# Offset starting counts for the selection, recurrence and store semaphores, and a peeled, reordered query-projection loop on the scalar engine

A Trainium2 kernel in raw Bass, reviewed for correctness before it was run.

## The reference

~~~python
import math
import jax, jax.numpy as jnp
from jax import lax
import numpy as np
D_MODEL = 1024
BATCH = 1
SEQ = 1024
DEPTH = 1
DEC_BATCH = 1
DEC_SEQ = 64
PAST_LEN = 512
CHUNK = 64
Q_BLOCK = 128
D_LRU = 1024
N_LRU_HEADS = 8
LRU_HEAD = D_LRU // N_LRU_HEADS
CONV_W = 4
LRU_C = 8.0
N_HEADS = 8
N_KV_HEADS = 2
HEAD_DIM = 128
GROUP = N_HEADS // N_KV_HEADS
D_ATT = N_HEADS * HEAD_DIM
KV_DIM = N_KV_HEADS * HEAD_DIM
N_IDX_HEADS = 8
IDX_DIM = 64
TOPK_MAX = 256
D_MIX = D_LRU + D_ATT
IN_SPLITS = (D_LRU, D_LRU, D_ATT, KV_DIM, KV_DIM, D_ATT, N_IDX_HEADS * IDX_DIM, IDX_DIM, N_IDX_HEADS)
IN_OFFSETS = (1024, 2048, 3072, 3328, 3584, 4608, 5120, 5184)
D_IN = 5192
EPS = 1e-6
kernel_name = "hybrid_rglru_dsa_stream_step"
def rms_norm(x, g):
    xf = x.astype(jnp.float32)
    y = xf * lax.rsqrt(jnp.mean(xf * xf, axis=-1, keepdims=True) + EPS)
    return (y * g.astype(jnp.float32)).astype(x.dtype)
def causal_conv(u, buf, w, b):
    T = u.shape[1]
    up = jnp.concatenate([buf.astype(u.dtype), u], axis=1)
    y = b
    for j in range(CONV_W):
        y = y + up[:, j:j + T] * w[j]
    return y, up[:, -(CONV_W - 1):]
def _lru_combine(left, right):
    a1, b1 = left
    a2, b2 = right
    return a1 * a2, a2 * b1 + b2
def rg_lru(u, h0, w_r, b_r, w_i, b_i, lam, reset_first):
    B, T, _ = u.shape
    uf = u.astype(jnp.float32)
    uh = uf.reshape(B, T, N_LRU_HEADS, LRU_HEAD)
    r = jax.nn.sigmoid(jnp.einsum('bthi,hij->bthj', uh, w_r.astype(jnp.float32)) + b_r.astype(jnp.float32)).reshape(B, T, D_LRU)
    gi = jax.nn.sigmoid(jnp.einsum('bthi,hij->bthj', uh, w_i.astype(jnp.float32)) + b_i.astype(jnp.float32)).reshape(B, T, D_LRU)
    log_a = -LRU_C * r * jax.nn.softplus(-lam.astype(jnp.float32))
    a = jnp.exp(log_a)
    mult = jnp.sqrt(-jnp.expm1(2.0 * log_a))
    if reset_first:
        mult = mult.at[:, 0].set(1.0)
    bterm = mult * gi * uf
    a_cum, b_cum = lax.associative_scan(_lru_combine, (a, bterm), axis=1)
    h = b_cum + a_cum * h0.astype(jnp.float32)[:, None]
    return h, h[:, -1]
def dsa_block(q, iq, iw, q_pos, k_all, v_all, ik_all, topk):
    B, Tq = q.shape[0], q.shape[1]
    L = k_all.shape[1]
    neg = jnp.finfo(jnp.float32).min
    key_pos = jnp.arange(L)
    adm = (key_pos[None, :] // CHUNK) <= (q_pos[:, None] // CHUNK)
    s = jnp.einsum('bthd,bsd->bths', iq.astype(jnp.float32), ik_all.astype(jnp.float32))
    score = jnp.einsum('bths,bth->bts', jax.nn.relu(s), iw.astype(jnp.float32))
    score = jnp.where(adm[None], score, neg)
    _, idx = lax.top_k(score, topk)
    valid = (idx // CHUNK) <= (q_pos[None, :, None] // CHUNK)
    kg = jax.vmap(lambda kk, ii: kk[ii])(k_all, idx)
    vg = jax.vmap(lambda vv, ii: vv[ii])(v_all, idx)
    qg = q.reshape(B, Tq, N_KV_HEADS, GROUP, HEAD_DIM).astype(jnp.float32)
    logits = jnp.einsum('bthgd,btkhd->bthgk', qg, kg.astype(jnp.float32)) * (HEAD_DIM ** -0.5)
    logits = jnp.where(valid[:, :, None, None, :], logits, neg)
    p = jax.nn.softmax(logits, axis=-1)
    o = jnp.einsum('bthgk,btkhd->bthgd', p, vg.astype(jnp.float32))
    return o.reshape(B, Tq, D_ATT)
def layer(x, c, conv_buf, h0, k_past, v_past, ik_past, pos0, reset_first,
          w_mod, b_mod, g_norm, w_in, conv_w, conv_b, w_r, b_r, w_i, b_i,
          lru_lambda, g_a, g_b, w_out):
    B, T, _ = x.shape
    dt = x.dtype
    mod = jax.nn.silu(c) @ w_mod + b_mod
    shift, scale, gate = jnp.split(mod, 3, axis=-1)
    hn = rms_norm(x, g_norm) * (1.0 + scale[:, None]) + shift[:, None]
    u = hn @ w_in
    xa, za, q, k, v, zb, iq, ik, iw = jnp.split(u, IN_OFFSETS, axis=-1)
    xa_c, conv_new = causal_conv(xa, conv_buf, conv_w, conv_b)
    h, h_last = rg_lru(xa_c, h0, w_r, b_r, w_i, b_i, lru_lambda, reset_first)
    ya = rms_norm(h.astype(dt), g_a) * jax.nn.silu(za)
    q = q.reshape(B, T, N_HEADS, HEAD_DIM)
    k = k.reshape(B, T, N_KV_HEADS, HEAD_DIM)
    v = v.reshape(B, T, N_KV_HEADS, HEAD_DIM)
    iq = iq.reshape(B, T, N_IDX_HEADS, IDX_DIM)
    iw = iw * ((N_IDX_HEADS * IDX_DIM) ** -0.5)
    k_all = jnp.concatenate([k_past.astype(dt), k], axis=1)
    v_all = jnp.concatenate([v_past.astype(dt), v], axis=1)
    ik_all = jnp.concatenate([ik_past.astype(dt), ik], axis=1)
    L = k_all.shape[1]
    topk = min(TOPK_MAX, L // 4)
    q_pos = pos0 + jnp.arange(T)
    if T >= Q_BLOCK and T % Q_BLOCK == 0:
        nblk = T // Q_BLOCK
        def to_blocks(a):
            return jnp.moveaxis(a.reshape((B, nblk, Q_BLOCK) + a.shape[2:]), 1, 0)
        ob = lax.map(lambda a: dsa_block(a[0], a[1], a[2], a[3], k_all, v_all, ik_all, topk),
                     (to_blocks(q), to_blocks(iq), to_blocks(iw), q_pos.reshape(nblk, Q_BLOCK)))
        ob = jnp.moveaxis(ob, 0, 1).reshape(B, T, D_ATT)
    else:
        ob = dsa_block(q, iq, iw, q_pos, k_all, v_all, ik_all, topk)
    yb = rms_norm(ob.astype(dt), g_b) * jax.nn.silu(zb)
    y = jnp.concatenate([ya, yb], axis=-1) @ w_out
    x_out = x + gate[:, None] * y
    return x_out, k, v, ik, h_last.astype(dt), conv_new
def setup_inputs(seed: int = 0) -> dict:
    key = jax.random.key(seed)
    ks = jax.random.split(key, 24)
    f32 = jnp.float32
    nrm = lambda k, s, sc: jax.random.normal(k, s, f32) * sc
    u = jax.random.uniform(ks[20], (DEPTH, D_LRU), f32, 0.9, 0.999)
    p = u ** (1.0 / LRU_C)
    lru_lambda = jnp.log(p) - jnp.log1p(-p)
    return {
        "x_prompt": nrm(ks[0], (BATCH, SEQ, D_MODEL), 1.0),
        "x_sample": nrm(ks[1], (DEC_BATCH, DEC_SEQ, D_MODEL), 1.0),
        "c_prompt": nrm(ks[2], (BATCH, D_MODEL), 1.0),
        "c_sample": nrm(ks[3], (DEC_BATCH, D_MODEL), 1.0),
        "cache_k": nrm(ks[4], (DEPTH, DEC_BATCH, PAST_LEN, N_KV_HEADS, HEAD_DIM), 1.0),
        "cache_v": nrm(ks[5], (DEPTH, DEC_BATCH, PAST_LEN, N_KV_HEADS, HEAD_DIM), 1.0),
        "cache_idx_k": nrm(ks[6], (DEPTH, DEC_BATCH, PAST_LEN, IDX_DIM), 1.0),
        "state_lru_h": nrm(ks[7], (DEPTH, DEC_BATCH, D_LRU), 0.5),
        "state_conv": nrm(ks[8], (DEPTH, DEC_BATCH, CONV_W - 1, D_LRU), 1.0),
        "w_mod": nrm(ks[9], (DEPTH, D_MODEL, 3 * D_MODEL), 0.5 * D_MODEL ** -0.5),
        "b_mod": nrm(ks[10], (DEPTH, 3 * D_MODEL), 0.02),
        "g_norm": 1.0 + nrm(ks[11], (DEPTH, D_MODEL), 0.02),
        "w_in": nrm(ks[12], (DEPTH, D_MODEL, D_IN), D_MODEL ** -0.5),
        "conv_w": nrm(ks[13], (DEPTH, CONV_W, D_LRU), CONV_W ** -0.5),
        "conv_b": nrm(ks[14], (DEPTH, D_LRU), 0.02),
        "w_r": nrm(ks[15], (DEPTH, N_LRU_HEADS, LRU_HEAD, LRU_HEAD), LRU_HEAD ** -0.5),
        "b_r": nrm(ks[16], (DEPTH, N_LRU_HEADS, LRU_HEAD), 0.02),
        "w_i": nrm(ks[17], (DEPTH, N_LRU_HEADS, LRU_HEAD, LRU_HEAD), LRU_HEAD ** -0.5),
        "b_i": nrm(ks[18], (DEPTH, N_LRU_HEADS, LRU_HEAD), 0.02),
        "lru_lambda": lru_lambda,
        "g_a": 1.0 + nrm(ks[19], (DEPTH, D_LRU), 0.02),
        "g_b": 1.0 + nrm(ks[21], (DEPTH, D_ATT), 0.02),
        "w_out": nrm(ks[22], (DEPTH, D_MIX, D_MODEL), D_MIX ** -0.5),
        "g_final": 1.0 + nrm(ks[23], (D_MODEL,), 0.02),
    }
def reference(x_prompt, x_sample, c_prompt, c_sample, cache_k, cache_v, cache_idx_k,
              state_lru_h, state_conv, w_mod, b_mod, g_norm, w_in, conv_w, conv_b,
              w_r, b_r, w_i, b_i, lru_lambda, g_a, g_b, w_out, g_final):
    dt = x_prompt.dtype
    Bp = x_prompt.shape[0]
    past_len = cache_k.shape[2]
    xp, xs = x_prompt, x_sample
    kp_l, vp_l, ikp_l, hp_l, cp_l = [], [], [], [], []
    ks_l, vs_l, iks_l, hs_l, cs_l = [], [], [], [], []
    for l in range(DEPTH):
        w = (w_mod[l], b_mod[l], g_norm[l], w_in[l], conv_w[l], conv_b[l], w_r[l], b_r[l],
             w_i[l], b_i[l], lru_lambda[l], g_a[l], g_b[l], w_out[l])
        xp, kp, vp, ikp, hp, cp = layer(
            xp, c_prompt,
            jnp.zeros((Bp, CONV_W - 1, D_LRU), dt), jnp.zeros((Bp, D_LRU), dt),
            jnp.zeros((Bp, 0, N_KV_HEADS, HEAD_DIM), dt), jnp.zeros((Bp, 0, N_KV_HEADS, HEAD_DIM), dt),
            jnp.zeros((Bp, 0, IDX_DIM), dt), 0, True, *w)
        xs, ks_, vs, iks, hs, cs = layer(
            xs, c_sample, state_conv[l], state_lru_h[l], cache_k[l], cache_v[l], cache_idx_k[l],
            past_len, False, *w)
        kp_l.append(kp); vp_l.append(vp); ikp_l.append(ikp); hp_l.append(hp); cp_l.append(cp)
        ks_l.append(ks_); vs_l.append(vs); iks_l.append(iks); hs_l.append(hs); cs_l.append(cs)
    y_prompt = rms_norm(xp, g_final)
    y_sample = rms_norm(xs, g_final)
    return (y_prompt, y_sample,
            jnp.stack(kp_l), jnp.stack(vp_l), jnp.stack(ikp_l), jnp.stack(hp_l), jnp.stack(cp_l),
            jnp.stack(ks_l), jnp.stack(vs_l), jnp.stack(iks_l), jnp.stack(hs_l), jnp.stack(cs_l))
_drawn_inputs = setup_inputs
def setup_inputs(seed=0):
    import zlib
    import numpy as np
    out = dict(_drawn_inputs(seed))
    spreads = {}
    factors = {'g_norm': 2.771, 'b_r': 8.0, 'b_i': 7.042, 'g_a': 8.0, 'g_b': 8.0, 'g_final': 2.902}
    for name, (base, spread) in spreads.items():
        noise = np.random.default_rng([zlib.crc32(name.encode()), seed]).standard_normal(out[name].shape)
        drawn = base * np.exp(spread * noise) if base else spread * noise
        out[name] = __import__('jax').numpy.asarray(drawn.astype(out[name].dtype))
    for name, factor in factors.items():
        out[name] = (out[name] * factor).astype(out[name].dtype)
    return out
~~~

## The kernel before

This version passed the check below.

Parts that the change does not touch are left out, as marked.

~~~python
import concourse.bass as bass
import concourse.mybir as mybir
import numpy as np
from concourse.alu_op_type import AluOpType as ALU
F32 = mybir.dt.float32
F32R = mybir.dt.float32r
BF16 = mybir.dt.bfloat16
ACT = mybir.ActivationFunctionType
AX = mybir.AxisListType
P = 128
D = 1024
KT = D // P
T_PROMPT = 1024
T_SAMPLE = 64
S0 = T_PROMPT + 4
TP = S0 + T_SAMPLE
NCH = 3
CH = TP // NCH
CHUNK = 64
PAST = 512
NKEY = T_PROMPT + PAST + T_SAMPLE
NH, NKV, GROUP = 8, 2, 4
IDX = 64
TOPK_P, TOPK_S = 256, 144
EPS = 1e-6
NEG = -3.4028234663852886e38
TAKEN = -3.0e38
BIAS = -1.0e30
SM_SCALE = P ** -0.5
IW_SCALE = (NH * IDX) ** -0.5
NT = 9
ROUND_ONE_TILES = (7, 6, 5, 4, 3, 2)
XA, ZA, QQ, KK, VV, ZB, IQ, IK = 0, 1024, 2048, 3072, 3328, 3584, 4608, 5120
V_SHIFT, V_SCALE, V_GATE, V_GN, V_CW, V_CB, V_LAM, V_BR, V_BI, V_GA, V_GB, V_H0, V_SC, V_DECAY, NVEC = (
    0, 8, 16, 24, 32, 64, 72, 80, 88, 96, 104, 112, 120, 144, 160)
J_IQ, J_Q, J_K, J_V, J_LRU, J_ZB, J_END = 1, 5, 13, 15, 17, 33, 41
S_LRU, S_ZB = 17, 49
SETS_PER_STEP = 4
# ... lines 39 to 53 left out
SCORES = score_at(NT - 1) + PAST + T_SAMPLE
BIASES = bias_at(NT - 1) + PAST + T_SAMPLE
INDEX_TILES = (7, 6, 5, 4, 3, 2, 8)
INDEX_UNITS = [(i, h, p) for i in INDEX_TILES for h in range(NH) for p in range(len(pieces_of(i)))]
PASSES = [(i, g) for i in (0, 1, 8, 2, 3, 4, 5, 6, 7) for g in range(NKV)]
# ... lines 59 to 61 left out
def attention_order():
    steps = [("head", u) for u in range(GROUP)] + [("turn", 0)]
    x = 0
    for a, (i, g) in enumerate(PASSES):
# ... lines 66 to 69 left out
        for t in range(kts):
            last = t == kts - 1
            if last:
                steps += heads
                heads = []
            if more or not last:
                steps.append(("turn", x + 1))
            steps.append(("mix", x))
# ... lines 78 to 82 left out
TURNS = [(a, t) for a, (i, g) in enumerate(PASSES) for t in range(len(key_tiles(i)))]
SHARED_ROUNDS = TOPK_S // 8
Q_ROUNDS = 13
TOPK_ROUNDS = TOPK_P // 8
EARLY = (5, 4, 3, 2)
LATE = ((7, 6), (7, 6))
PER_STEP = 2 * (len(EARLY) + sum(len(tiles) for tiles in LATE))
def build(nc, a):
    def sem(name):
        return nc.alloc_semaphore(name)
# ... lines 93 to 126 left out
    best = keep.take("best", [P, 7, 8], F32)
    held = soft[:, 0, 0:1]
    lasts = keep.take("lasts", [P, 8, 8], F32)
    lasts_t = keep.take("lasts_t", [64, P], F32)
# ... lines 131 to 145 left out
    zs = Zone(zone_s)
    stage = zs.take("stage", [P, 2, TP], F32)
    zone_x = zs.end
    z = Zone(zone_x)
# ... lines 150 to 223 left out
    ps = nc.alloc_psum_tensor("ps", [P, 8, 512], F32)
    q_s = nc.dram_tensor("q_scratch", [NH, P, TP], F32, kind="Internal").ap()
    k_s = nc.dram_tensor("k_scratch", [NKV, P, TP], F32, kind="Internal").ap()
    zb_s = nc.dram_tensor("zb_scratch", [NH, P, TP], F32, kind="Internal").ap()
    y_s = nc.dram_tensor("y_scratch", [2, KT, P, TP], F32, kind="Internal").ap()
# ... lines 229 to 277 left out
    masked = sem("masked")
    select = sem("select")
    staged = [sem(f"staged_out{i}") for i in range(2)]
    kv_t = sem("kv_t")
    kv_read = sem("kv_read")
# ... lines 283 to 297 left out
    mult_done = sem("mult_done")
    lru = sem("lru")
    hsq_step = sem("hsq_step")
    ya_out = sem("ya_out")
    zb_scaled = sem("zb_scaled")
    lasts_ready = sem("lasts_ready")
# ... lines 304 to 363 left out
    with block:
        @block.sync
        def _(sp):
            def load_w(j, col, width=P):
                if not isinstance(j, int) or j >= 2:
                    sp.wait_ge(w_lo_done, j - 1)
                slot = load_w.slot
# ... lines 371 to 405 left out
            sp.dma_start(a["ik_sample"].rearrange("l b t d -> (l b t) d"),
                         ikw_rows[0:T_SAMPLE, 8, 0:IDX]).then_inc(ik_out, 16)
            load_w(J_Q, QQ)
            load_w(J_Q + 1, QQ + P)
            def store_q(j, head, slot):
                sp.wait_ge(set_read, 3 * j + 3)
                sp.dma_start(q_s[bass.ds(head, 1)].rearrange("h p t -> (h p) t"), stage[:, slot, :]).then_inc(staged[slot], 16)
            with sp.Fori(0, 4) as i:
                for u in range(2):
                    load_w(i * 2 + (J_Q + 2 + u), i * (2 * P) + (QQ + P * (2 + u)))
                    store_q(i * 2 + (J_Q + u), i * 2 + u, (J_Q + u) % 2)
            kv_dst = []
            for n, which in ((0, "k"), (0, "v")):
# ... lines 419 to 421 left out
            for m in range(4):
                j = J_K + m
                if m < 2:
                    load_w(j + 2, KK + P * (m + 2))
                    sp.wait_ge(set_read, 3 * j + 3)
                    sp.dma_start(k_s[m], stage[:, j % 2, :]).then_inc(staged[j % 2], 16)
                else:
                    load_w(j + 2, XA if m == 2 else ZA)
                if m >= 1:
                    sp.wait_ge(kv_read, 3 * m)
                    sp.dma_start(kv_dst[m - 1][0], kv_rows[:, (m - 1) % 2, 0:8, :]).then_inc(kv_out[(m - 1) % 2], 16)
                    sp.dma_start(kv_dst[m - 1][1], kv_rows[0:T_SAMPLE, (m - 1) % 2, 8, :]).then_inc(kv_out[(m - 1) % 2], 16)
            def load_gates(i):
                sp.dma_start(gw_raw[:, 0, :], a["w_r"][0, bass.ds(i, 1)].rearrange("h i j -> (h i) j")).then_inc(gw_in, 16)
                sp.dma_start(gw_raw[:, 1, :], a["w_i"][0, bass.ds(i, 1)].rearrange("h i j -> (h i) j")).then_inc(gw_in, 16)
            sp.wait_ge(index_added, len(INDEX_UNITS))
            sp.wait_ge(ik_out, 32)
            load_gates(0)
            sp.wait_ge(kv_read, 12)
            sp.dma_start(kv_dst[3][0], kv_rows[:, 1, 0:8, :]).then_inc(kv_out[1], 16)
            sp.dma_start(kv_dst[3][1], kv_rows[0:T_SAMPLE, 1, 8, :]).then_inc(kv_out[1], 16)
            def load_gate_block(i):
                if not isinstance(i, int) or i > 0:
                    sp.wait_ge(gate_ready, i)
                sp.dma_start(wg_raw[:, :, :], w_mod[:, :, bass.ds(i * P + 2 * D, P)]).then_inc(wg_in, 16)
            def store_ya(i):
                sp.wait_ge(lru, i * 7 + 7)
                sp.dma_start(y_s[0, bass.ds(i, 1)].rearrange("h p t -> (h p) t"), y_a[:, :]).then_inc(ya_out, 16)
            load_gate_block(0)
            load_w(J_LRU + 2, XA + P)
            load_w(J_LRU + 3, ZA + P)
            def lru_step(i, col_xa, col_za):
                load_w(i * 2 + (J_LRU + 4), col_xa)
                load_w(i * 2 + (J_LRU + 5), col_za)
                sp.wait_ge(gw_lo_done, i + 1)
                load_gates(i + 1)
                load_gate_block(i + 1)
                store_ya(i)
            with sp.Fori(0, 6) as i:
                lru_step(i, i * P + (XA + 2 * P), i * P + (ZA + 2 * P))
            lru_step(6, ZB, ZB + P)
            load_w(J_ZB + 2, ZB + 2 * P)
            load_w(J_ZB + 3, ZB + 3 * P)
            def store_zb(m):
                slot = (J_ZB + m) % 2
                sp.wait_ge(zb_scaled, m + 1)
                sp.dma_start(zb_s[m], stage[:, slot, :]).then_inc(staged[slot], 16)
            def load_keys():
                sp.wait_ge(v_lo_done, 2)
                for g in range(NKV):
                    sp.dma_start(k_raw[:, g, 0:T_PROMPT], k_s[g, :, 0:T_PROMPT]).then_inc(k_in, 16)
                    sp.dma_start(k_raw[:, g, T_PROMPT + PAST:], k_s[g, :, S0:]).then_inc(k_in, 16)
            def load_values():
                sp.wait_ge(ya_out, 128)
                sp.wait_ge(hsq_step, 17)
                sp.wait_ge(lru, 56)
                sp.wait_ge(gate_ready, KT)
                sp.wait_ge(kv_out[0], 64)
                sp.wait_ge(kv_out[1], 64)
                sp.dma_start(v_raw[:, 0:8, :], a["v_prompt"].rearrange(
                    "l b (s p) g d -> p (l b s) (g d)", p=P)).then_inc(v_in, 16)
                sp.dma_start(v_raw[:, 8:12, :], a["cache_v"].rearrange(
                    "l b (s p) g d -> p (l b s) (g d)", p=P)).then_inc(v_in, 16)
                sp.dma_start(v_raw[0:T_SAMPLE, 12, :], a["v_sample"].rearrange(
                    "l b t g d -> (l b t) (g d)")).then_inc(v_in, 16)
                sp.dma_start(cache_k_rows[:, :, :], a["cache_k"].rearrange(
                    "l b (s p) g d -> p (l b s) (g d)", p=P)).then_inc(ck_in, 16)
            load_w(J_ZB + 4, ZB + 4 * P)
            store_zb(0)
            store_ya(7)
            load_values()
            for m in range(1, 4):
                load_w(J_ZB + 4 + m, ZB + (4 + m) * P)
# ... lines 495 to 511 left out
            def load_q(p_):
                i, g = PASSES[p_]
                t0, rows_ = tile_at(i)
                if p_ == 0:
                    sp.wait_ge(k_lo_done, 1)
                    for s in range(2):
                        sp.wait_ge(staged[s], 16 * 4)
                if p_ >= 2:
                    sp.wait_ge(q_lo_done, p_ - 1)
# ... lines 521 to 523 left out
            def load_zb(p_):
                i, g = PASSES[p_]
                t0, rows_ = tile_at(i)
                if p_ == 0:
                    for s in range(2):
                        sp.wait_ge(staged[s], 16 * 9)
                if p_ >= 2:
                    sp.wait_ge(yb_done, p_ - 1)
# ... lines 532 to 554 left out
                load_wo(k)
            sp.dma_start(gf_rows[:, :], a["g_final"].rearrange("(b d) -> b d", b=1).broadcast_to([P, D])).then_inc(gf_in, 16)
            def load_y(e):
                t, half = e // 2, e % 2
                t0, rows_ = tile_at(t)
                if e >= 2:
                    sp.wait_ge(y_lo_done, e - 1)
                sp.dma_start(y_raw[:, e % 2, :, 0:rows_], y_s[half, :, :, t0:t0 + rows_].rearrange("k p t -> p k t")).then_inc(y_in[e % 2], 16)
            def load_x(t):
                rows_ = tile_at(t)[1]
                if t >= 2:
                    sp.wait_ge(out_step, 4 * (t - 1))
                sp.dma_start(x_res[0:rows_, t % 2, :], row_slice(x_rows, t)).then_inc(xres_in[t % 2], 16)
            def store_y(t):
                rows_ = tile_at(t)[1]
                sp.wait_ge(fin_done, t + 1)
                sp.dma_start(row_slice(y_rows, t), y_fin[0:rows_, t % 2, :]).then_inc(y_out[t % 2], 16)
            sp.wait_ge(ya_out, 128)
            sp.wait_ge(yb_out, 16 * len(PASSES))
            sp.wait_ge(osum, 3 * len(PASSES) + 1)
            sp.wait_ge(mixed, len(TURNS))
            for e in range(2):
                load_y(e)
            load_x(0)
            load_x(1)
            for t in range(NT):
                if t + 1 < NT:
                    load_y(2 * t + 2)
                    load_y(2 * t + 3)
                if 2 <= t + 1 < NT:
                    load_x(t + 1)
                store_y(t)
            sp.wait_ge(ik_out, 32)
            sp.wait_ge(kv_out[0], 64)
            sp.wait_ge(kv_out[1], 64)
# ... lines 590 to 593 left out
        def _(pool):
# ... lines 595 to 600 left out
            pool.memset(hsq[:, :], 0.0).then_inc(hsq_step, 1)
            def split_w(j, slot, width=P):
                pool.wait_ge(w_hi_done, j + 1)
                pool.tensor_tensor(w_lo[:, slot, :, 0:width], w_raw[:, slot, :, 0:width],
                                   f32(w_hi[:, slot, :, 0:width]), ALU.subtract).then_inc(w_lo_done, 1)
            split_w(0, 0, 72)
            for j in range(1, J_Q + 2):
                split_w(j, j % 2)
            with pool.Fori(0, 4) as i:
                for u in range(2):
                    split_w(i * 2 + (J_Q + 2 + u), (J_Q + u) % 2)
            for j in range(J_K + 2, J_LRU + 2):
                split_w(j, j % 2)
            def split_gates(i):
                pool.wait_ge(gw_hi_done, i + 1)
                pool.tensor_tensor(gw_lo[:, :, :], gw_raw[:, :, :], f32(gw_hi[:, :, :]), ALU.subtract).then_inc(gw_lo_done, 1)
            def split_conv(i):
                pool.wait_ge(conv_hi_done, i + 1)
                pool.tensor_tensor(conv_lo[:, :], conv[:, :], f32(conv_hi[:, :]), ALU.subtract).then_inc(conv_lo_done, 1)
            def gate_conv(i):
                pool.wait_ge(set_read, i * 12 + (3 * S_LRU + 15))
                pool.tensor_tensor(gate_i[:, :], gate_i[:, :], conv[:, :], ALU.mult).then_inc(gated_u, 1)
            def square_hidden(i):
                pool.wait_ge(lru, i * 7 + 5)
                pool.tensor_tensor(mult[:, :], hidden[:, :], hidden[:, :], ALU.mult).then_inc(hsq_step, 1)
                pool.wait_ge(hsq_step, i * 2 + 2)
                pool.tensor_tensor(hsq[:, :], hsq[:, :], mult[:, :], ALU.add).then_inc(hsq_step, 1)
            split_gates(0)
            split_w(J_LRU + 2, J_LRU % 2)
            split_conv(0)
            split_w(J_LRU + 3, (J_LRU + 1) % 2)
            split_w(J_LRU + 4, J_LRU % 2)
            with pool.Fori(0, 7) as i:
                gate_conv(i)
                split_gates(i + 1)
                split_w(i * 2 + (J_LRU + 5), (J_LRU + 1) % 2)
                split_conv(i + 1)
                square_hidden(i)
                split_w(i * 2 + (J_LRU + 6), J_LRU % 2)
            def scale_zb(m):
                slot = (J_ZB + m) % 2
                pool.wait_ge(set_read, 3 * (S_ZB + m) + 3 if m else 3 * (S_ZB - 2) + 3)
                pool.tensor_tensor(stage[:, slot, :], stage[:, slot, :],
                                   vec[:, V_GB + m:V_GB + m + 1].broadcast_to([P, TP]), ALU.mult).then_inc(zb_scaled, 1)
            gate_conv(7)
            scale_zb(0)
            split_w(J_ZB + 3, (J_ZB + 3) % 2)
            square_hidden(7)
            for m in range(1, KT):
                scale_zb(m)
                if J_ZB + 3 + m < J_END:
                    split_w(J_ZB + 3 + m, (J_ZB + 3 + m) % 2)
                if m == 3:
                    pool.wait_ge(v_hi_done, 2)
# ... lines 655 to 694 left out
        def _(act):
# ... lines 696 to 698 left out
            for i in range(NT):
                n = tile_at(i)[1]
                act.wait_ge(x_in_s[i], 16)
                if i >= 2:
                    act.wait_ge(sq_done, i - 1)
                nc.scalar.activation(stage[0:n, i % 2, 0:D], x_in[0:n, i, :], ACT.Square,
                                     accum_out=ssq[0:n, 0, i:i + 1]).then_inc(sq_done, 1)
            def root(n):
# ... lines 707 to 713 left out
            for i in range(NT):
# ... lines 715 to 717 left out
                nc.scalar.activation(x_t[:, :, t0:t0 + n],
                                     ps[:, b:b + 2, :].rearrange("p b (k t) -> p (b k) t", t=P)[:, :, 0:n],
                                     ACT.Copy).then_inc(xt_read, 1)
            def split_w(slot, loads, s_before=None, width=P):
                act.wait_ge(w_landed[slot], loads * 16)
                if s_before is not None:
                    act.wait_ge(set_ready, s_before)
                nc.scalar.activation(w_hi[:, slot, :, 0:width], w_raw[:, slot, :, 0:width], ACT.Copy).then_inc(w_hi_done, 1)
            split_w(0, 1, None, 72)
            split_w(1, 1)
            for k in range(KT):
                act.wait_ge(h_full, 2 * k + 2)
                nc.scalar.activation(h_hi[:, k, :], x_t[:, k, :], ACT.Copy).then_inc(h_hi_done, 1)
            def read_set(s, dst, func, m=P, bias=None):
                for c in range(NCH):
                    act.wait_ge(set_ready, s * 3 + (c + 1))
                    b = 3 * (read_set.parity) + c
                    d = dst[0:m, CH * c:CH * (c + 1)]
                    if bias is None:
# ... lines 737 to 739 left out
                    x.then_inc(set_read, 1)
                read_set.parity = 1 - read_set.parity
            read_set.parity = 0
            read_set(0, stage[:, 0, :], ACT.Copy, 72)
            split_w(0, 2, 3)
            act.wait_ge(ik_t, 1)
            nc.scalar.activation(ikw_rows[:, 0:5, :], ps[:, 7, 0:360].rearrange("p (t w) -> p t w", w=72),
# ... lines 747 to 749 left out
            nc.scalar.activation(ikw_rows[0:T_SAMPLE, 8, :], ps[0:T_SAMPLE, 7, 216:288], ACT.Copy).then_inc(ik_read, 1)
            for m in range(4):
                j = J_IQ + m
                if m == 1:
                    act.wait_ge(ik_parts, 12)
                if m >= 2:
                    act.wait_ge(iq_done, 4 * (m - 1))
                read_set(j, stage[:, j % 2, :], ACT.Copy)
                split_w(j % 2, (j + 2) // 2 + 1, 3 * j + 3)
            for u, (i, h, p_) in enumerate(INDEX_UNITS):
                rows_ = tile_at(i)[1]
                n = pieces_of(i)[p_][1]
                act.wait_ge(index_ready, u + 1)
                if u >= 3:
                    act.wait_ge(index_added, u - 2)
                nc.scalar.activation(relu[0:rows_, u % 3, 0:n], ps[0:rows_, 6 + u % 2, 0:n], ACT.Relu).then_inc(relu_done, 1)
            act.wait_ge(iq_done, 16)
            with act.Fori(0, 4) as i:
                for u in range(2):
                    slot = (J_Q + u) % 2
                    act.wait_ge(staged[slot], i * 16)
                    read_set(i * 2 + (J_Q + u), stage[:, slot, :], ACT.Copy)
                    split_w(slot, i + ((J_Q + 2 + u) // 2 + 1), i * 6 + (3 * (J_Q + u) + 3))
            def read_rows(m):
                slot = m % 2
                if m == 0:
                    act.wait_ge(ik_out, 32)
                    act.wait_ge(index_added, len(INDEX_UNITS))
                if m >= 2:
                    act.wait_ge(kv_out[slot], 32)
                act.wait_ge(kv_t, 3 * m + 1)
                nc.scalar.activation(kv_rows[:, slot, 0:4, :], ps[:, 6, :].rearrange("p (t w) -> p t w", w=P),
                                     ACT.Copy).then_inc(kv_read, 1)
                act.wait_ge(kv_t, 3 * m + 2)
                nc.scalar.activation(kv_rows[:, slot, 4:8, :], ps[:, 7, :].rearrange("p (t w) -> p t w", w=P),
                                     ACT.Copy).then_inc(kv_read, 1)
                act.wait_ge(kv_t, 3 * m + 3)
                nc.scalar.activation(kv_rows[0:T_SAMPLE, slot, 8, :], ps[0:T_SAMPLE, 6, 0:P], ACT.Copy).then_inc(kv_read, 1)
            for m in range(4):
                j = J_K + m
                if m < 2:
                    act.wait_ge(staged[j % 2], 64)
                else:
                    act.wait_ge(staged[j % 2], 80)
                    act.wait_ge(kv_t, 3 * (m - 1))
                read_set(j, stage[:, j % 2, :], ACT.Copy)
                split_w(j % 2, (j + 2) // 2 + 1, 3 * j + 3)
                if m >= 1:
                    read_rows(m - 1)
# ... lines 799 to 806 left out
            def read_xa(i, s):
                take_cols(conv_cols, i).then_inc(conv_cols_done, 1)
                act.wait_ge(taps, i * 3 + 1)
                read_set(s, padded[:, 3:3 + TP], ACT.Copy)
                act.wait_ge(set_read, s * 3 + 3)
                act.wait_ge(conv_cols_done, i + 1)
                nc.scalar.activation(padded[:, S0:S0 + 3], conv_cols[:, V_SC // 8:V_SC // 8 + 3],
                                     ACT.Copy).then_inc(pad_edge, 1)
            def first_tap(i):
                act.wait_ge(gw_in, i * 32 + 32)
                nc.scalar.activation(gw_hi[:, :, :], gw_raw[:, :, :], ACT.Copy).then_inc(gw_hi_done, 1)
                act.wait_ge(pad_edge, i + 1)
                if not isinstance(i, int) or i > 0:
                    act.wait_ge(gated_u, i)
                nc.scalar.activation(conv[:, :], padded[:, 0:TP], ACT.Identity, bias=ccol(V_CB),
                                     scale=ccol(V_CW)).then_inc(tap0, 1)
            def round_conv(i):
                act.wait_ge(taps, i * 3 + 4)
                nc.scalar.activation(conv_hi[:, :], conv[:, :], ACT.Copy).then_inc(conv_hi_done, 1)
            read_set.parity = S_LRU % 2
            split_w(J_LRU % 2, (J_LRU + 2) // 2 + 1, S_LRU * 3 + 3)
            read_xa(0, S_LRU)
            first_tap(0)
            round_conv(0)
            def lru_step(i, last):
                s0 = i * SETS_PER_STEP + (S_LRU + 1)
                read_set.parity = (S_LRU + 1) % 2
                split_w((J_LRU + 1) % 2, i + ((J_LRU + 3) // 2 + 1), s0 * 3 + 3)
                take_cols(gate_cols_now, i).then_inc(gate_cols_done, 1)
                act.wait_ge(lru, i * 7)
                read_set(s0, silu_z[:, :], ACT.Silu)
                if last:
                    read_zb(0, s0 + 1)
                    split_w(J_ZB % 2, (J_ZB + 2) // 2 + 1, s0 * 3 + 6)
                else:
                    split_w(J_LRU % 2, i + ((J_LRU + 4) // 2 + 1), s0 * 3 + 6)
                    read_xa(i + 1, s0 + 1)
                act.wait_ge(gate_cols_done, i + 1)
                read_set(s0 + 2, gate_r[:, :], ACT.Sigmoid, bias=gcol(V_BR))
                read_set(s0 + 3, gate_i[:, :], ACT.Sigmoid, bias=gcol(V_BI))
                act.wait_ge(set_read, s0 * 3 + 9)
                nc.scalar.activation(tanh_t[:, :], gate_r[:, :], ACT.Tanh, scale=gcol(V_DECAY))
                nc.scalar.activation(decay_t[:, :], gate_r[:, :], ACT.Exp, scale=gcol(V_DECAY + 8)).then_inc(decays, 1)
                act.wait_ge(decays, i * 2 + 1)
                act.wait_ge(hsq_step, i * 2 + 1)
                nc.scalar.activation(mult[:, :], decay_t[:, :], ACT.Square).then_inc(decays, 1)
                if not last:
                    first_tap(i + 1)
                act.wait_ge(mult_sq, i + 1)
                nc.scalar.activation(mult[:, :], mult[:, :], ACT.Sqrt).then_inc(mult_done, 1)
                if not last:
                    round_conv(i + 1)
            def read_zb(m, s):
                slot = (J_ZB + m) % 2
                act.wait_ge(staged[slot], 16 * (m // 2) + 80)
                read_set(s, stage[:, slot, :], ACT.Silu)
            with act.Fori(0, 7) as i:
                lru_step(i, False)
            lru_step(7, True)
            read_set.parity = (S_ZB + 1) % 2
            for m in range(1, KT):
                if J_ZB + 2 + m < J_END:
                    split_w((J_ZB + m) % 2, (J_ZB + 2 + m) // 2 + 1, 3 * (S_ZB + m) + 3)
                read_zb(m, S_ZB + m)
                if m == 3:
# ... lines 872 to 956 left out
        def _(pe):
# ... lines 958 to 988 left out
            def project(j, s, slot, width=P, first=False):
                pe.wait_ge(w_lo_done, j + 1)
                for c in range(NCH):
                    if not first:
                        pe.wait_ge(set_read, s * 3 + (c + 1 - 6))
                    out = ps[0:width, 3 * project.parity + c, 0:CH]
# ... lines 995 to 1003 left out
            def j_is_zero(j):
                return isinstance(j, int) and j == 0
            pe.wait_ge(xt_read, NT)
            project(0, 0, 0, 72, True)
# ... lines 1008 to 1015 left out
            for i in range(NT):
# ... lines 1017 to 1019 left out
                c = 72 * (i if i < 5 else i - 5)
                x = nc.tensor.transpose(ps[0:n, 7, c:c + 72], stage[0:72, 0, t0:t0 + n], ident[0:72, 0:72])
                if i in (4, NT - 1):
                    x.then_inc(ik_t, 1)
# ... lines 1024 to 1029 left out
            for u, (i, h, p_) in enumerate(INDEX_UNITS):
# ... lines 1031 to 1037 left out
                nc.tensor.matmul(out, iq_parts[:, h, t0:t0 + rows_], ik_lo[:, k0:k0 + n], start=False,
                                 stop=True).then_inc(index_ready, 1)
            with pe.Fori(0, 4) as i:
                for u in range(2):
                    project(i * 2 + (J_Q + u), i * 2 + (J_Q + u), (J_Q + u) % 2)
            def turn_rows(m):
                slot = (J_K + m) % 2
                pe.wait_ge(set_read, 3 * (J_K + m) + 3)
                for part, tiles in enumerate((range(0, 4), range(4, 8), (8,))):
# ... lines 1047 to 1054 left out
                    for q, i in enumerate(tiles):
                        t0, n = tile_at(i)
                        x = nc.tensor.transpose(ps[0:n, bank, P * q:P * (q + 1)], stage[:, slot, t0:t0 + n], ident[:, :])
                    x.then_inc(kv_t, 1)
            for m in range(4):
# ... lines 1060 to 1066 left out
            def lru_step(i):
# ... lines 1068 to 1080 left out
                pe.wait_ge(wg_in, i * 16 + 16)
                for k in range(KT):
                    x = nc.tensor.matmul(ps[:, 7, bass.ds(i * 2, 2)], wg_raw[:, k, :], silc[:, k, :],
                                         start=(k == 0), stop=(k == KT - 1))
                x.then_inc(gate_ready, 1)
            with pe.Fori(0, 8) as i:
                lru_step(i)
            project.parity = (S_ZB + 1) % 2
            with pe.Fori(0, 2) as i:
                for u in range(2):
                    m = 1 + u
                    project(i * 2 + (J_ZB + m), i * 2 + (S_ZB + m), (J_ZB + m) % 2)
            pe.wait_ge(hsq_step, 17)
            for i in range(NT):
                t0, n = tile_at(i)
                x = nc.tensor.matmul(ps[0:n, 6, 2 * i:2 * i + 2], hsq[:, t0:t0 + n], ones[:, 0:2], start=True, stop=True)
            x.then_inc(ssa_ready, 1)
            pe.wait_ge(lru, 56)
            pe.wait_ge(gate_read, 1)
            nc.tensor.transpose(ps[0:64, 7, 0:P], lasts[:, :, :].rearrange("p v b -> p (v b)"), ident[:, :]).then_inc(lasts_ready, 1)
            project(J_ZB + 5, S_ZB + 5, (J_ZB + 5) % 2)
            pe.wait_ge(ck_in, 16)
            for g in range(NKV):
                pe.wait_ge(ssa_read if g == 0 else lasts_read, 2 if g == 0 else 1)
                for t in range(4):
                    x = nc.tensor.transpose(ps[:, 6 + g, P * t:P * (t + 1)], cache_k_rows[:, t, P * g:P * (g + 1)], ident[:, :])
                x.then_inc(ck_t, 1)
            project(J_ZB + 6, S_ZB + 6, (J_ZB + 6) % 2)
            project(J_ZB + 7, S_ZB + 7, (J_ZB + 7) % 2)
            pe.wait_ge(ck_read, 2)
            def probs_of(u):
                return probs_a[:, u % 8, :] if u % 8 < 4 else probs_b[:, u % 8 - 4, :]
            def diag_of(u):
                return diag_a[:, u % 8, :] if u % 8 < 4 else diag_b[:, u % 8 - 4, :]
            pe.wait_ge(k_lo_done, 1)
# ... lines 1116 to 1195 left out
        def _(dve):
            V = nc.vector
# ... lines 1198 to 1262 left out
            n_ik = 0
            for src, k0, n in ((stage[0:IDX, 0, 0:T_PROMPT], 0, T_PROMPT), (ps[0:IDX, 6, :], T_PROMPT, PAST),
                               (stage[0:IDX, 0, S0:TP], T_PROMPT + PAST, T_SAMPLE)):
                cols = slice(k0, k0 + n)
                V.tensor_copy(ik_hi[0:IDX, cols], src).then_inc(ik_parts, 1)
# ... lines 1268 to 1276 left out
            for m in range(4):
                j = J_IQ + m
                src = stage[:, j % 2, :]
                dve.wait_ge(set_read, 3 * j + 3)
                V.tensor_copy(iq_parts[lower, 2 * m, :], src[lower]).then_inc(iq_done, 1)
# ... lines 1282 to 1299 left out
                x.then_inc(index_added, 1)
            dve.wait_ge(index_added, len(INDEX_UNITS))
            for i in ROUND_ONE_TILES:
                end = score_at(i) + P * (i + 1)
                V.memset(scores[0:CHUNK, end - CHUNK:end], NEG).then_inc(masked, 1)
            dve.wait_ge(masked, len(ROUND_ONE_TILES))
            def select_round(tiles, before):
                w = {i: (scores[0:tile_at(i)[1], score_at(i):score_at(i) + keys_of(i)[1]],
                         best[0:tile_at(i)[1], min(i, 8) - 2, :]) for i in tiles}
                dve.wait_ge(select, before)
                V.memset(held, 0.0)
                for i in tiles:
                    V.max(w[i][1], w[i][0]).then_inc(select, 1)
                dve.wait_ge(select, before + len(tiles))
                V.memset(held, 0.0)
                for i in tiles:
                    V.match_replace(w[i][0], w[i][1], w[i][0], TAKEN).then_inc(select, 1)
            with dve.Fori(0, Q_ROUNDS) as i:
                select_round(INDEX_TILES, i * 14)
            with dve.Fori(0, SHARED_ROUNDS - Q_ROUNDS) as i:
                select_round((8,), i * 2 + 14 * Q_ROUNDS)
            n_select = 14 * Q_ROUNDS + 2 * (SHARED_ROUNDS - Q_ROUNDS)
            V.memset(padded[:, 0:3], 0.0).then_inc(taps, 1)
            def col(v, i):
                return vec[:, bass.ds(i + v, 1)]
            def other_taps(i):
                dve.wait_ge(tap0, i + 1)
                V.tensor_copy(lasts[:, 0:3, bass.ds(i, 1)], padded[:, T_PROMPT:T_PROMPT + 3].unsqueeze(2))
                V.tensor_copy(lasts[:, 3:6, bass.ds(i, 1)], padded[:, TP:TP + 3].unsqueeze(2))
                for j in range(1, 4):
                    V.scalar_tensor_tensor(conv[:, :], padded[:, j:j + TP], col(V_CW + 8 * j, i), conv[:, :],
                                           ALU.mult, ALU.add).then_inc(taps, 1)
                    dve.wait_ge(taps, i * 3 + (j + 1))
            def lru_step(i, last):
                select_round(EARLY, i * PER_STEP + n_select)
                dve.wait_ge(decays, i * 2 + 2)
                V.scalar_tensor_tensor(mult[:, :], mult[:, :], 1.0, tanh_t[:, :], ALU.add, ALU.mult).then_inc(mult_sq, 1)
                if not last:
                    other_taps(i + 1)
                dve.wait_ge(mult_done, i + 1)
                V.memset(mult[:, 0:1], 1.0).then_inc(lru, 1)
                V.memset(decay_t[:, S0 - 1:S0], 0.0).then_inc(lru, 1)
                dve.wait_ge(gated_u, i + 1)
                dve.wait_ge(lru, i * 7 + 2)
                V.tensor_tensor(mult[:, :], mult[:, :], gate_i[:, :], ALU.mult).then_inc(lru, 1)
                dve.wait_ge(lru, i * 7 + 3)
                V.tensor_copy(mult[:, S0 - 1:S0], col(V_H0, i)).then_inc(lru, 1)
                dve.wait_ge(lru, i * 7 + 4)
                dve.wait_ge(hsq_step, i * 2 + 1)
                V.tensor_tensor_scan(hidden[:, :], decay_t[:, :], mult[:, :], 0.0, ALU.mult, ALU.add).then_inc(lru, 1)
                dve.wait_ge(lru, i * 7 + 5)
                V.tensor_copy(lasts[:, 6:8, bass.ds(i, 1)],
                              hidden[:, T_PROMPT - 1:TP:TP - T_PROMPT].unsqueeze(2)).then_inc(lru, 1)
                if not isinstance(i, int) or i > 0:
                    dve.wait_ge(ya_out, i * 16)
                V.scalar_tensor_tensor(y_a[:, :], hidden[:, :], col(V_GA, i), silu_z[:, :], ALU.mult, ALU.mult).then_inc(lru, 1)
                done = 2 * len(EARLY)
                for tiles in LATE:
                    select_round(tiles, i * PER_STEP + (n_select + done))
                    done += 2 * len(tiles)
            other_taps(0)
            with dve.Fori(0, 7) as i:
                lru_step(i, False)
            lru_step(7, True)
            n_select += PER_STEP * KT
            dve.wait_ge(gate_ready, KT)
            V.tensor_tensor(gate_cols[:, :, :], ps[:, 7, 0:16].rearrange("p (m b) -> p m b", b=2),
                            vec[:, V_GATE:V_GATE + 8].unsqueeze(2).broadcast_to([P, 8, 2]), ALU.add).then_inc(gate_read, 1)
            left = {i: TOPK_ROUNDS - Q_ROUNDS - KT * sum(i in tiles for tiles in (EARLY, *LATE)) for i in ROUND_ONE_TILES}
            few = min(left.values())
            with dve.Fori(0, few) as i:
                select_round(ROUND_ONE_TILES, i * 12 + n_select)
            n_select += 12 * few
            others = tuple(i for i in ROUND_ONE_TILES if left[i] > few)
            with dve.Fori(0, max(left.values()) - few) as i:
                select_round(others, i * (2 * len(others)) + n_select)
            n_select += 2 * len(others) * (max(left.values()) - few)
            dve.wait_ge(ssa_read, 2)
            inv_rms(1, ssq[:, 1, :], rstd[:, 1, :])
            dve.wait_ge(kv_out[0], 64)
            dve.wait_ge(kv_out[1], 64)
            dve.wait_ge(ya_out, 128)
            dve.wait_ge(select, n_select)
            n0 = bias_at(2)
            V.memset(bias[:, 0:n0], 0.0).then_inc(bias_done, 1)
            dve.wait_ge(bias_done, 1)
            for i in (0, 1):
                end = bias_at(i) + P * (i + 1)
                V.memset(bias[0:CHUNK, end - CHUNK:end], BIAS).then_inc(bias_done, 1)
            V.tensor_scalar(bias[:, n0:bias_at(8)], scores[:, 0:score_at(8)], TAKEN, BIAS,
                            ALU.not_equal, ALU.mult).then_inc(bias_done, 1)
            V.tensor_scalar(bias[0:T_SAMPLE, bias_at(8):], scores[0:T_SAMPLE, score_at(8):], TAKEN, BIAS,
                            ALU.not_equal, ALU.mult).then_inc(bias_done, 1)
            dve.wait_ge(bias_done, 5)
            def probs_of(u):
                return probs_a[:, u % 8, :] if u % 8 < 4 else probs_b[:, u % 8 - 4, :]
            def diag_of(u):
                return diag_a[:, u % 8, :] if u % 8 < 4 else diag_b[:, u % 8 - 4, :]
            def invert(u):
# ... lines 1399 to 1485 left out
TURNS_UPTO = [sum(len(key_tiles(i)) for i, _ in PASSES[:p + 1]) for p in range(len(PASSES))]
_INS = ["x_prompt", "x_sample", "c_prompt", "c_sample", "cache_k", "cache_v", "cache_idx_k", "state_lru_h",
        "state_conv", "w_mod", "b_mod", "g_norm", "w_in", "conv_w", "conv_b", "w_r", "b_r", "w_i", "b_i",
        "lru_lambda", "g_a", "g_b", "w_out", "g_final"]
_OUTS = [("y_prompt", (1, T_PROMPT, D)), ("y_sample", (1, T_SAMPLE, D)),
# ... lines 1491 to 1494 left out
def kernel(**inputs):
    import concourse.bacc as bacc
    from concourse.bass_utils import run_bass_kernel_spmd
    nc = bacc.Bacc("TRN2", target_bir_lowering=False, num_devices=1)
    arrays, aps = {}, {}
    for name in _INS:
        x = np.ascontiguousarray(inputs[name])
        arrays[f"in_{name}"] = x
        aps[name] = nc.dram_tensor(f"in_{name}", x.shape, mybir.dt.from_np(x.dtype), kind="ExternalInput").ap()
    for name, shape in _OUTS:
        aps[name] = nc.dram_tensor(f"out_{name}", shape, F32, kind="ExternalOutput").ap()
# ... lines 1506 to 1509 left out
~~~

## The change

The change removes waits whose target is zero on the first trip of a loop. `select`, `lru` and `ya_out` each receive one extra increment from a small Vector memset before their loops, and every wait on them is raised by one, so the first trip waits for a real count. On the scalar engine the first pair of query sets is peeled out of the loop. The rounding of the next weight block is also issued ahead of the read of the finished set, so that GpSimd and TensorE get their next operand sooner.

~~~diff
--- before.py
+++ after.py
@@ -444,9 +444,9 @@
                 if not isinstance(i, int) or i > 0:
                     sp.wait_ge(gate_ready, i)
                 sp.dma_start(wg_raw[:, :, :], w_mod[:, :, bass.ds(i * P + 2 * D, P)]).then_inc(wg_in, 16)
             def store_ya(i):
-                sp.wait_ge(lru, i * 7 + 7)
+                sp.wait_ge(lru, i * 7 + 8)
                 sp.dma_start(y_s[0, bass.ds(i, 1)].rearrange("h p t -> (h p) t"), y_a[:, :]).then_inc(ya_out, 16)
             load_gate_block(0)
             load_w(J_LRU + 2, XA + P)
             load_w(J_LRU + 3, ZA + P)
@@ -471,11 +471,11 @@
                 for g in range(NKV):
                     sp.dma_start(k_raw[:, g, 0:T_PROMPT], k_s[g, :, 0:T_PROMPT]).then_inc(k_in, 16)
                     sp.dma_start(k_raw[:, g, T_PROMPT + PAST:], k_s[g, :, S0:]).then_inc(k_in, 16)
             def load_values():
-                sp.wait_ge(ya_out, 128)
+                sp.wait_ge(ya_out, 129)
                 sp.wait_ge(hsq_step, 17)
-                sp.wait_ge(lru, 56)
+                sp.wait_ge(lru, 57)
                 sp.wait_ge(gate_ready, KT)
                 sp.wait_ge(kv_out[0], 64)
                 sp.wait_ge(kv_out[1], 64)
                 sp.dma_start(v_raw[:, 0:8, :], a["v_prompt"].rearrange(
@@ -568,9 +568,9 @@
             def store_y(t):
                 rows_ = tile_at(t)[1]
                 sp.wait_ge(fin_done, t + 1)
                 sp.dma_start(row_slice(y_rows, t), y_fin[0:rows_, t % 2, :]).then_inc(y_out[t % 2], 16)
-            sp.wait_ge(ya_out, 128)
+            sp.wait_ge(ya_out, 129)
             sp.wait_ge(yb_out, 16 * len(PASSES))
             sp.wait_ge(osum, 3 * len(PASSES) + 1)
             sp.wait_ge(mixed, len(TURNS))
             for e in range(2):
@@ -620,9 +620,9 @@
             def gate_conv(i):
                 pool.wait_ge(set_read, i * 12 + (3 * S_LRU + 15))
                 pool.tensor_tensor(gate_i[:, :], gate_i[:, :], conv[:, :], ALU.mult).then_inc(gated_u, 1)
             def square_hidden(i):
-                pool.wait_ge(lru, i * 7 + 5)
+                pool.wait_ge(lru, i * 7 + 6)
                 pool.tensor_tensor(mult[:, :], hidden[:, :], hidden[:, :], ALU.mult).then_inc(hsq_step, 1)
                 pool.wait_ge(hsq_step, i * 2 + 2)
                 pool.tensor_tensor(hsq[:, :], hsq[:, :], mult[:, :], ALU.add).then_inc(hsq_step, 1)
             split_gates(0)
@@ -763,14 +763,19 @@
                 if u >= 3:
                     act.wait_ge(index_added, u - 2)
                 nc.scalar.activation(relu[0:rows_, u % 3, 0:n], ps[0:rows_, 6 + u % 2, 0:n], ACT.Relu).then_inc(relu_done, 1)
             act.wait_ge(iq_done, 16)
-            with act.Fori(0, 4) as i:
+            def read_q(i, u):
+                slot = (J_Q + u) % 2
+                if not isinstance(i, int):
+                    act.wait_ge(staged[slot], i * 16)
+                split_w(slot, i + ((J_Q + 2 + u) // 2 + 1), i * 6 + (3 * (J_Q + u) + 3))
+                read_set(i * 2 + (J_Q + u), stage[:, slot, :], ACT.Copy)
+            for u in range(2):
+                read_q(0, u)
+            with act.Fori(1, 4) as i:
                 for u in range(2):
-                    slot = (J_Q + u) % 2
-                    act.wait_ge(staged[slot], i * 16)
-                    read_set(i * 2 + (J_Q + u), stage[:, slot, :], ACT.Copy)
-                    split_w(slot, i + ((J_Q + 2 + u) // 2 + 1), i * 6 + (3 * (J_Q + u) + 3))
+                    read_q(i, u)
             def read_rows(m):
                 slot = m % 2
                 if m == 0:
                     act.wait_ge(ik_out, 32)
@@ -832,9 +837,9 @@
                 s0 = i * SETS_PER_STEP + (S_LRU + 1)
                 read_set.parity = (S_LRU + 1) % 2
                 split_w((J_LRU + 1) % 2, i + ((J_LRU + 3) // 2 + 1), s0 * 3 + 3)
                 take_cols(gate_cols_now, i).then_inc(gate_cols_done, 1)
-                act.wait_ge(lru, i * 7)
+                act.wait_ge(lru, i * 7 + 1)
                 read_set(s0, silu_z[:, :], ACT.Silu)
                 if last:
                     read_zb(0, s0 + 1)
                     split_w(J_ZB % 2, (J_ZB + 2) // 2 + 1, s0 * 3 + 6)
@@ -1094,9 +1099,9 @@
             for i in range(NT):
                 t0, n = tile_at(i)
                 x = nc.tensor.matmul(ps[0:n, 6, 2 * i:2 * i + 2], hsq[:, t0:t0 + n], ones[:, 0:2], start=True, stop=True)
             x.then_inc(ssa_ready, 1)
-            pe.wait_ge(lru, 56)
+            pe.wait_ge(lru, 57)
             pe.wait_ge(gate_read, 1)
             nc.tensor.transpose(ps[0:64, 7, 0:P], lasts[:, :, :].rearrange("p v b -> p (v b)"), ident[:, :]).then_inc(lasts_ready, 1)
             project(J_ZB + 5, S_ZB + 5, (J_ZB + 5) % 2)
             pe.wait_ge(ck_in, 16)
@@ -1313,14 +1318,17 @@
                 dve.wait_ge(select, before + len(tiles))
                 V.memset(held, 0.0)
                 for i in tiles:
                     V.match_replace(w[i][0], w[i][1], w[i][0], TAKEN).then_inc(select, 1)
+            V.memset(held, 0.0).then_inc(select, 1)
             with dve.Fori(0, Q_ROUNDS) as i:
-                select_round(INDEX_TILES, i * 14)
+                select_round(INDEX_TILES, i * 14 + 1)
             with dve.Fori(0, SHARED_ROUNDS - Q_ROUNDS) as i:
-                select_round((8,), i * 2 + 14 * Q_ROUNDS)
-            n_select = 14 * Q_ROUNDS + 2 * (SHARED_ROUNDS - Q_ROUNDS)
+                select_round((8,), i * 2 + (14 * Q_ROUNDS + 1))
+            n_select = 1 + 14 * Q_ROUNDS + 2 * (SHARED_ROUNDS - Q_ROUNDS)
             V.memset(padded[:, 0:3], 0.0).then_inc(taps, 1)
+            V.memset(held, 0.0).then_inc(lru, 1)
+            V.memset(held, 0.0).then_inc(ya_out, 1)
             def col(v, i):
                 return vec[:, bass.ds(i + v, 1)]
             def other_taps(i):
                 dve.wait_ge(tap0, i + 1)
@@ -1339,20 +1347,19 @@
                 dve.wait_ge(mult_done, i + 1)
                 V.memset(mult[:, 0:1], 1.0).then_inc(lru, 1)
                 V.memset(decay_t[:, S0 - 1:S0], 0.0).then_inc(lru, 1)
                 dve.wait_ge(gated_u, i + 1)
-                dve.wait_ge(lru, i * 7 + 2)
+                dve.wait_ge(lru, i * 7 + 3)
                 V.tensor_tensor(mult[:, :], mult[:, :], gate_i[:, :], ALU.mult).then_inc(lru, 1)
-                dve.wait_ge(lru, i * 7 + 3)
+                dve.wait_ge(lru, i * 7 + 4)
                 V.tensor_copy(mult[:, S0 - 1:S0], col(V_H0, i)).then_inc(lru, 1)
-                dve.wait_ge(lru, i * 7 + 4)
+                dve.wait_ge(lru, i * 7 + 5)
                 dve.wait_ge(hsq_step, i * 2 + 1)
                 V.tensor_tensor_scan(hidden[:, :], decay_t[:, :], mult[:, :], 0.0, ALU.mult, ALU.add).then_inc(lru, 1)
-                dve.wait_ge(lru, i * 7 + 5)
+                dve.wait_ge(lru, i * 7 + 6)
                 V.tensor_copy(lasts[:, 6:8, bass.ds(i, 1)],
                               hidden[:, T_PROMPT - 1:TP:TP - T_PROMPT].unsqueeze(2)).then_inc(lru, 1)
-                if not isinstance(i, int) or i > 0:
-                    dve.wait_ge(ya_out, i * 16)
+                dve.wait_ge(ya_out, i * 16 + 1)
                 V.scalar_tensor_tensor(y_a[:, :], hidden[:, :], col(V_GA, i), silu_z[:, :], ALU.mult, ALU.mult).then_inc(lru, 1)
                 done = 2 * len(EARLY)
                 for tiles in LATE:
                     select_round(tiles, i * PER_STEP + (n_select + done))
@@ -1377,9 +1384,9 @@
             dve.wait_ge(ssa_read, 2)
             inv_rms(1, ssq[:, 1, :], rstd[:, 1, :])
             dve.wait_ge(kv_out[0], 64)
             dve.wait_ge(kv_out[1], 64)
-            dve.wait_ge(ya_out, 128)
+            dve.wait_ge(ya_out, 129)
             dve.wait_ge(select, n_select)
             n0 = bias_at(2)
             V.memset(bias[:, 0:n0], 0.0).then_inc(bias_done, 1)
             dve.wait_ge(bias_done, 1)
~~~

## The check

The check is the build for the chip, then a run in the instruction-level simulator with its race detector on. The run must end, and the outputs must be finite and agree with the reference within bounds. The ways it can end:

A. it passes
B. a data race: two accesses to the same memory (SBUF, PSUM or DRAM) that nothing orders, a PSUM bank conflict among them
C. a semaphore race: a wait that different increments can meet, or an increment or clear that is not ordered with a wait and can change what the wait sees
D. deadlock or hang: instructions wait on each other for ever, whether the build finds the cycle, the simulator stops, or the run times out
E. NaN or inf turns up in an output or on the way
F. wrong values: finite, but they differ from the reference by more than the check allows
G. a read of memory that was never written or still holds another tile's data, or an access out of bounds
H. the build refuses the kernel: no space, an operand or instruction that the hardware rules do not allow, or a check of the builder such as low-precision accumulation
I. the chip stops the program with an error

## The review, before the run

**`lru` counts.** The preset gives 1 and each step adds 7: two memsets, multiply, copy, scan, `lasts` copy, `y_a`. At step i the values run 7i+2 through 7i+8.
- The multiply waits for 7i+3, after both memsets. The copy waits for 7i+4 and the scan for 7i+5.
- Pool's square and the `lasts` copy wait for 7i+6, the scan's count. `store_ya` waits for 7i+8.
- ACT waits for 7i+1 before refilling `silu_z`, which means step i-1 is complete.
- The total is 57, matching PE and `load_values`.

All visible waits agree. Left-out lines are assumed to hold no other wait on these semaphores.

**New dependency on ACT.** `act.wait_ge(lru, i * 7 + 1)` at i=0 needs the preset, which DVE issues after 18 selection rounds. `read_xa(0)` already needs `taps` ≥ 1 from the memset just before it, and those rounds need nothing from ACT's LRU step. No cycle.

**`select` counts.** 1 + 14·13 + 2·5 = 193 enters the LRU steps. Each adds 2·(4+2+2) = 16 = `PER_STEP`. Later waits build on `n_select`, so the offset carries through.

**`ya_out`.** It now mixes one Vector increment with DMA increments of 16. The Trainium skill's DMA page advises a dedicated semaphore that is zero at first DMA use, so this is unorthodox. The order still holds. DVE waits for 1 before writing `y_a`; that write raises `lru` to 8; only then does SP start the first store. Trip i waits for 16i+1, reachable only when i stores have fully landed. The final value is 129. A builder rule against mixing is possible, but nothing shown supports one.

**Query loop, weights.** The order is now `split_w` for j+2, then `read_set` for j.
- `split_w` waits for all three chunks of set j, so PE has finished with `w_hi[slot]`.
- The load of j+2 waits for `w_lo_done` ≥ j+1, so Pool has read the old halves.
- SP's preceding `store_q(j-1)` needs `read_set(j-1)`, which ACT issues before this split.
- PE's set j+1 uses the other PSUM parity and needs only set j-1 read.

No cycle here.

**Query loop, counts.** The peeled loads are 4 for block 7 in slot 1 and 5 for block 8 in slot 0, both right. Five `read_set` calls precede, so parity is 1 at set 5. The peel makes two calls and keeps it. `Fori(1, 4)` covers i = 1, 2, 3, and `staged[slot]` ≥ 16i matches one store per slot per trip. The first pair needs no `staged` wait because `iq_done` ≥ 16 frees `stage`.

**`held`, the least trusted place.** `held` is one column of `soft`. In the old code each repeated memset of it followed a wait on a later Vector instruction's increment, so the previous write was known to be complete. The new select preset keeps that, because the next memset follows `select` ≥ 1.

The other two presets do not:

`V.memset(held, 0.0).then_inc(lru, 1)`
`V.memset(held, 0.0).then_inc(ya_out, 1)`

They write the same bytes back to back with no wait between. The first also overwrites `held` after the last `select_round((8,), ...)`, whose second memset is followed only by `match_replace` and the `padded` memset, again with no wait.

The kernel elsewhere orders even same-engine write-after-write. ACT waits on `sq_done` before reusing a Square dump that no visible line reads. DVE waits on `bias_done` before the overlapping bias memsets. ACT waits on its own `set_read` before overwriting the edge of `padded`. DVE waits on `lru` before `mult[:, S0 - 1:S0]`. This suggests the detector does not accept program order on a pipelined engine. The stored value is zero either way, so only the detector could object. If it accepts in-order writes on one engine, the change passes.

**Numerics, shapes, uninitialised reads.** No arithmetic, layout or dtype changes. `held` is only written in the visible lines until attention.

Chances: A 33%, B 52%, C 6%, D 3%, E 0.5%, F 1%, G 1%, H 3%, I 0.5%.
Forecast: B

## The result

The version failed with a data race.

~~~text
RaceCondition: Single-core race (core 0)
WRITE(soft_59) without proper synchronization with prior op WRITE(soft_59) which is DVE instruction #419, but this WRITE is only synchronized with DVE instructions through #418.
Prior Instruction I-7287 : DVE Memset wait:S[select]>=R[DVE_tmp_7284] out=[dt.float32@soft_59_set:[[32, 128], [1, 1]]] mode=Const constant=0 
Current Instruction I-7292 : DVE Memset out=[dt.float32@soft_59_set:[[32, 128], [1, 1]]] mode=Const constant=0  update:S[lru]++1
~~~

## The repair

A later version passed the same check. Against the failing version:

~~~diff
--- before.py
+++ after.py
@@ -1313,27 +1313,27 @@
                          best[0:tile_at(i)[1], min(i, 8) - 2, :]) for i in tiles}
                 dve.wait_ge(select, before)
                 V.memset(held, 0.0)
                 for i in tiles:
                     V.max(w[i][1], w[i][0]).then_inc(select, 1)
                 dve.wait_ge(select, before + len(tiles))
                 V.memset(held, 0.0)
                 for i in tiles:
                     V.match_replace(w[i][0], w[i][1], w[i][0], TAKEN).then_inc(select, 1)
-            V.memset(held, 0.0).then_inc(select, 1)
+            V.memset(soft[:, 3, 0:1], 0.0).then_inc(select, 1)
             with dve.Fori(0, Q_ROUNDS) as i:
                 select_round(INDEX_TILES, i * 14 + 1)
             with dve.Fori(0, SHARED_ROUNDS - Q_ROUNDS) as i:
                 select_round((8,), i * 2 + (14 * Q_ROUNDS + 1))
             n_select = 1 + 14 * Q_ROUNDS + 2 * (SHARED_ROUNDS - Q_ROUNDS)
             V.memset(padded[:, 0:3], 0.0).then_inc(taps, 1)
-            V.memset(held, 0.0).then_inc(lru, 1)
-            V.memset(held, 0.0).then_inc(ya_out, 1)
+            V.memset(soft[:, 1, 0:1], 0.0).then_inc(lru, 1)
+            V.memset(soft[:, 2, 0:1], 0.0).then_inc(ya_out, 1)
             def col(v, i):
                 return vec[:, bass.ds(i + v, 1)]
             def other_taps(i):
                 dve.wait_ge(tap0, i + 1)
                 V.tensor_copy(lasts[:, 0:3, bass.ds(i, 1)], padded[:, T_PROMPT:T_PROMPT + 3].unsqueeze(2))
                 V.tensor_copy(lasts[:, 3:6, bass.ds(i, 1)], padded[:, TP:TP + 3].unsqueeze(2))
                 for j in range(1, 4):
                     V.scalar_tensor_tensor(conv[:, :], padded[:, j:j + TP], col(V_CW + 8 * j, i), conv[:, :],
                                            ALU.mult, ALU.add).then_inc(taps, 1)
~~~

## Which parts matter

Each of these was run through the same check:

- only the part of the repair at lines 1322 to 1322 (from `V.memset(held, 0.0).then_inc(select, 1)`) of the failing version: failed with a data race, as before
- only the part of the repair at lines 1329 to 1330 (from `V.memset(held, 0.0).then_inc(lru, 1)`) of the failing version: passed the check

## Why

The fault is in a memset added ahead of the recurrence:

`V.memset(held, 0.0).then_inc(lru, 1)`

`held` is `soft[:, 0, 0:1]`, the column that `select_round` already clears. The tool names two Vector memsets of `soft_59` over the same column. The current one, I-7292, carries `update:S[lru]++1`, which among the memsets of `held` matches only this line.

The prior one, instruction #419, carries a wait on `select`. Both memsets in a round follow such a wait, so the sync limit has to tell them apart. The last round before the presets is the last trip of `select_round((8,), ...)`. In code order it is:

1. Wait for `select` ≥ `before`, then clear `held`.
2. `V.max`, which increments `select`.
3. Wait for `select` ≥ `before + 1`, then clear `held` again.
4. `V.match_replace`, which increments `select`.

If #419 were the clear in step 1, the wait in step 3 would already have proved it complete, because that wait needs the later `V.max`. So #419 is the clear in step 3. Its own wait proves Vector work through the `V.max`, which is #418, and this is the limit the message gives.

After step 3 come the `match_replace`, the `padded` memset and then the `lru` memset. No Vector wait stands among them. The increments that could prove #419 complete are those of the `match_replace` and the `padded` memset, and no Vector wait needs either before `held` is written again. The detector therefore sees two writes to the same bytes with only program order between them.

The next line has the same defect:

`V.memset(held, 0.0).then_inc(ya_out, 1)`

It writes the same column with no wait after the `lru` memset or after #419. The run stopped at the first race, so no message shows this second one.

In the repair, the changes at lines 1329 to 1330 move these two memsets to `soft[:, 1, 0:1]` and `soft[:, 2, 0:1]`. Those columns share no byte with `held` or with each other, so no unordered pair remains. That part alone passed the check. It removes the overlap itself and hides no dependency, since each memset exists only to supply one increment. Changing only one of the two lines was not run; by the reasoning above the line left on `held` would still race.

Line 1322, the `select` preset, has nothing to do with the failure. Changing it alone left the race as before, and leaving it on `held` passed. The next write of `held` after it follows `dve.wait_ge(select, before)` with `before` = 1 on the first trip, which proves the preset complete.

The raised wait targets, the mixed increments on `ya_out` and the peeled query loop are also not the cause, because the passing version keeps them all. An alternative repair would put `dve.wait_ge(select, n_select)` ahead of the `lru` memset, with a further wait on `lru` before the `ya_out` memset. That is not run.

The evidence does not settle which left-out lines use columns 1 and 2 of `soft`; it shows only that the check passes with them.

## On a chip

Probably no harm here: both writes store 0.0 and no visible line reads `held` near them, so either order leaves the same bytes. This rests on the code. The Trainium skill's VectorE page warns that the drain between Vector instructions is not a data-visibility fence, but its measurements are of same-engine reads after writes, and nothing shown measures two writes.

## The review in hindsight

The forecast was right, for the reason the tool gave. The deciding step was to ask, for each new memset of `held`, which wait proves the previous write of that column complete. The review saw that each repeated memset in the old rounds had such a wait, that the `select` preset keeps it, and that the `lru` and `ya_out` presets do not. It also named the exact earlier write: the second memset of the last `select_round((8,), ...)`, "followed only by `match_replace` and the `padded` memset, again with no wait".

It then answered the remaining question, whether the detector accepts program order on one engine, from the kernel's own habits. The wait on `lru` before `mult[:, S0 - 1:S0]` and the wait on `bias_done` before the overlapping bias memsets were sound evidence.

The partial runs confirm its split between the harmless preset and the other two. No real flaw shows in that chain.

## What to carry to other kernels

When a change adds an instruction only to raise a semaphore, check the bytes it writes as well as the counts. For each write to a shared scratch column, find the wait that proves the previous write complete: in this check, program order on one Vector engine was not enough, even for two memsets of the same constant. A wait on a Vector increment proves Vector work only up to the instruction whose increment meets it, so a write issued just after that instruction is still open. Giving each such dummy write its own column removed the race here.
